# A change to a kernel

A Trainium2 kernel in Tile. Each change is traced through the code before it is run; then its result is given, and at the end why.

## The inputs

From the reference program:

~~~python
D_MODEL = 2048
BATCH = 1
SEQ = 256
DEPTH = 2
N_MIXERS = 2
N_CONV_LAYERS = (DEPTH + N_MIXERS - 1) // N_MIXERS
N_ATTN_LAYERS = DEPTH // N_MIXERS
CONV_WIDTH = 31
DIFF_HEADS = 8
DIFF_HEAD_DIM = D_MODEL // (2 * DIFF_HEADS)
DIFF_V_DIM = 2 * DIFF_HEAD_DIM
D_FF = 4 * D_MODEL
ROPE_THETA = 10000.0
Q_BLOCK = 128
DEEPNORM_ALPHA = (2.0 * DEPTH) ** 0.25
DEEPNORM_BETA = (8.0 * DEPTH) ** -0.25
LN_EPS = 1e-5
RMS_EPS = 1e-5
LAMBDA_PARAM_STD = 0.1
MAX_POS_OFFSET = 1024
kernel_name = "hybrid_conformer_conv_diff_attn_deepnorm_adaln"
~~~

The reference program's inputs, by name, type and shape:

~~~text
x: float32 [1, 256, 2048]
c: float32 [1, 2048]
positions: int32 [1, 256]
ada_w: float32 [2, 2048, 12288]
ada_b: float32 [2, 12288]
ln_mix_g: float32 [2, 2048]
ln_mix_b: float32 [2, 2048]
ln_ffn_g: float32 [2, 2048]
ln_ffn_b: float32 [2, 2048]
conv_pw1_w: float32 [1, 2048, 4096]
conv_pw1_b: float32 [1, 4096]
conv_dw_w: float32 [1, 31, 2048]
conv_dw_b: float32 [1, 2048]
conv_ln_g: float32 [1, 2048]
conv_ln_b: float32 [1, 2048]
conv_pw2_w: float32 [1, 2048, 2048]
conv_pw2_b: float32 [1, 2048]
attn_qkv_w: float32 [1, 2048, 6144]
attn_lq1: float32 [1, 128]
attn_lk1: float32 [1, 128]
attn_lq2: float32 [1, 128]
attn_lk2: float32 [1, 128]
attn_subln_g: float32 [1, 256]
attn_o_w: float32 [1, 2048, 2048]
mlp_w1: float32 [2, 2048, 8192]
mlp_b1: float32 [2, 8192]
mlp_w2: float32 [2, 8192, 2048]
mlp_b2: float32 [2, 2048]
~~~

## The kernel

This version passes the check below. Parts that the changes do not touch are left out, as marked.

~~~python
import math
from contextlib import ExitStack
import numpy as np
import concourse.bass as bass
import concourse.tile as tile
from concourse import mybir
from concourse._compat import with_exitstack
from concourse.masks import make_identity
F32 = mybir.dt.float32
F32R = mybir.dt.float32r
I32 = mybir.dt.int32
AF = mybir.ActivationFunctionType
ALU = mybir.AluOpType
AX = mybir.AxisListType
PSUM = bass.MemoryType.PSUM
P = 128
D = 2048
S = 256
NT = S // P
KC = D // P
DFF = 4 * D
NG = 512
CW = 31
PAD = CW - 1
HD = 128
DEPTH = 2
RES = (0, 1)
ROT = (2, 3)
# ... lines 29 to 35 stand in the diff
AHEAD = 4
POOL_LO = (3,)
U_WAIT = 2
POOL_LEAD = (1,2,3)
POOL_TAIL = (-1,-3)
GF_LOAD = 16
M2 = (196, 207)
M1 = (3,17)
LATE_AT = 7
GF_USE = (2,0,1,1)
ACT_B = (0, 2)
# ... lines 47 to 53 stand in the diff
N_RAW = 4
# ... lines 55 to 60 stand in the diff
LN_EPS = 1e-5
RMS_EPS = 1e-5
LAMBDA_INIT = 0.8 - 0.6 * math.exp(-0.3 * 1)
NEG = -1e30
SH_M, SC_M, G_M, SH_F, SC_F, G_F = range(6)
TWO_PI = 2.0 * math.pi
C1 = 6.28125
C2 = float(np.float32(np.floor((TWO_PI - C1) * 2.0 ** 21) / 2.0 ** 21))
C3 = float(np.float32(TWO_PI - C1 - C2))
MAGIC = 1.5 * 2.0 ** 23
PI_IN = 3.1415925
@with_exitstack
def trunk(
    ctx: ExitStack,
    tc: tile.TileContext,
    x, c, positions, ada_w, ada_b, ln_mix_g, ln_mix_b, ln_ffn_g, ln_ffn_b,
    conv_pw1_w, conv_pw1_b, conv_dw_w, conv_dw_b, conv_ln_g, conv_ln_b,
    conv_pw2_w, conv_pw2_b, attn_qkv_w, attn_lq1, attn_lk1, attn_lq2, attn_lk2,
    attn_subln_g, attn_o_w, mlp_w1, mlp_b1, mlp_w2, mlp_b2, inv_freq, out,
):
    nc = tc.nc
    const = ctx.enter_context(tc.tile_pool(name="const", bufs=1))
    big = ctx.enter_context(tc.tile_pool(name="big", bufs=1))
    wraw = ctx.enter_context(tc.tile_pool(name="wraw", bufs=N_RAW))
    wsp = ctx.enter_context(tc.tile_pool(name="wsp", bufs=N_SP))
    work = ctx.enter_context(tc.tile_pool(name="work", bufs=2))
    small = ctx.enter_context(tc.tile_pool(name="small", bufs=2))
    dram = ctx.enter_context(tc.tile_pool(name="dram", bufs=2, space=bass.MemoryType.DRAM))
    early = ExitStack()
    araw = early.enter_context(tc.tile_pool(name="araw", bufs=2))
    econv = early.enter_context(tc.tile_pool(name="econv", bufs=1))
    late = {}
    ps_mm = ctx.enter_context(tc.tile_pool(name="ps_mm", bufs=4, space=PSUM))
    ps_tp = [early.enter_context(tc.tile_pool(name="ps_tp", bufs=3, space=PSUM))]
    ps_ada = early.enter_context(tc.tile_pool(name="ps_ada", bufs=1, space=PSUM))
    def tp_tile(name):
        return ps_tp[0].tile([P, 512], F32, tag="tp", name=name)
    def mm_bank(name):
        return ps_mm.tile([P, NG], F32, tag="mm", name=name)
    ident = const.tile([P, P], F32, name="ident")
    make_identity(nc, ident)
    ones = const.tile([P, P], F32, name="ones")
    nc.gpsimd.memset(ones, 1.0)
    neg_half = const.tile([P, 1], F32, name="neg_half")
    nc.gpsimd.memset(neg_half, -0.5)
    def inv_sqrt(dst, src, n):
        nc.gpsimd.tensor_tensor(dst, src, neg_half.broadcast_to([P, n]), op=ALU.pow)
    def load_rows(rows_list, name, queue=None):
        rt = work.tile([P, P], F32, tag="S", name=f"rows_{name}", bufs=3)
        o = 0
        for r in rows_list:
            (queue or nc.scalar).dma_start(rt[o:o + r.shape[0], :], r)
            o += r.shape[0]
        return rt[:o, :]
    def as_cols(rt, name):
        n = rt.shape[0]
        pt = tp_tile(f"pt_{name}")
        nc.tensor.transpose(out=pt[:, :n], in_=rt, identity=ident[:n, :n])
# ... lines 119 to 145 stand in the diff
    nc.vector.tensor_tensor(cond, cond, cT, op=ALU.mult)
    condr = const.tile([P, KC, 32], F32, tag="early1", name="condr")
    nc.vector.tensor_copy(condr, cond.unsqueeze(2).broadcast_to([P, KC, 32]))
    z = big.tile([P, NT, D], F32, name="z")
    ticks, put_off, trailing = [0], [], []
    def defer(n, fn):
        put_off.append((ticks[0] + n, fn))
    def tick(n=1):
        ticks[0] += n
        due = [f for d, f in put_off if d <= ticks[0]]
        put_off[:] = [(d, f) for d, f in put_off if d > ticks[0]]
        for f in due:
            f()
        flush()
    def flush():
        while trailing:
            trailing.pop(0)()
    adab = []
    mods = {}
    def mod_tile(i, v):
        return const.tile([P, KC], F32, name=f"mod_{i}_{v}")
    def ada_raw(name, first):
        if first:
            n_raw[0] += 1
            if n_raw[0] % 4 in (3, 0):
                return ux[:, n_raw[0] % 4 // 3 * 2048:(n_raw[0] % 4 // 3 + 1) * 2048]
        return araw.tile([P, 2048], F32, tag="araw", name=name)
    n_raw = [0]
    ux = big.tile([P, 4096], F32, tag="uTh", name="conv_ux")
    def slice_tiles(i, v, f0, nf, first):
        n0, w = (v * KC + f0) * P, nf * P
        per = 2048 // w
        av = ada_w[i].rearrange("(kc p) n -> p kc n", p=P)
        def load(a):
            t = ada_raw(f"aw_{i}_{v}_{f0}_{a}", first)
            tv = t.rearrange("p (j n) -> p j n", n=w)
            nc.sync.dma_start(tv, av[:, per * a:per * (a + 1), n0:n0 + w])
            return tv
        return load, per, w
    def ada_slice_dve_steps(i, v, f0, nf, m, first=True):
        st = {}
        load, per, w = slice_tiles(i, v, f0, nf, first)
        def finish():
            pt = tp_tile(f"apt_{i}_{v}_{f0}")
            for f in range(nf):
                nc.tensor.matmul(pt[:, f:f + 1], lhsT=st["acc"][:, f * P:(f + 1) * P], rhs=ones[:, 0:1],
                                 start=True, stop=True)
            nc.vector.tensor_tensor(m[:, f0:f0 + nf], pt[:, :nf], adab[i][:, v * KC + f0:v * KC + f0 + nf],
                                    op=ALU.add)
            if f0 + nf == KC:
                mods[(i, v)] = m
        def step(a):
            wv = st.pop(a, None)
            if wv is None:
                wv = load(a)
            for kc in range(a * per, (a + 1) * per):
                if kc == 0 and w > NG:
                    pool, tag = ((econv, "acc0") if f0 == 0 else (work, "bc_gb"))
                    st["acc"] = pool.tile([P, 2 * NG], F32, tag=tag, name=f"aacc_{i}_{v}_{f0}", bufs=1)
                elif kc == 0:
                    st["acc"] = work.tile([P, NG], F32, tag="C", name=f"aacc_{i}_{v}_{f0}")[:, :w]
                if kc == 0:
                    nc.vector.tensor_scalar(st["acc"], wv[:, 0, :], cond[:, 0:1], None, ALU.mult)
# ... lines 209 to 211 left out
            if kc == KC - 1 and not first:
                defer(DVE_WAIT, finish)
        steps = [lambda a=a: step(a) for a in range(KC // per)]
        if first:
            return [lambda a=a: st.update({a: load(a)}) for a in range(KC // per)], steps, finish
        return steps
    def ada_slice_steps(i, v, f0, nf, m, first=False, apart=False):
        st = {}
        load, per, w = slice_tiles(i, v, f0, nf, first)
        def finish():
# ... lines 222 to 228 left out
            nc.vector.tensor_tensor(mf, mf, adab[i][:, v * KC + f0:v * KC + f0 + nf], op=ALU.add)
            if f0 + nf == KC:
                mods[(i, v)] = m
        def step(a):
# ... lines 233 to 241 left out
            if kc == KC - 1:
                st["rows"] = work.tile([P, NG], F32, tag="A", name=f"arow_{i}_{v}_{f0}")[:, :w]
                nc.scalar.copy(st["rows"], st["ps"])
                if not first:
                    defer(2, finish)
        steps = [lambda a=a: step(a) for a in range(KC // per)]
        if first:
            return [lambda a=a: st.update({a: load(a)}) for a in range(KC // per)], steps, finish
        if apart:
            return [lambda a=a: st.update({a: load(a)}) for a in range(KC // per)], steps
        return steps
    def ada_steps(i, v, q0=0, m=None):
        st = {}
        c0, nr = q0 * NG, 32 * (4 - q0)
        def step(kc):
            w = wraw.tile([P, 2048], F32, tag="raw", name=f"adaw_{i}_{v}_{kc}")[:, c0:]
# ... lines 258 to 264 left out
            if kc == KC - 1:
                st["m"] = m or mod_tile(i, v)
                def sums():
# ... lines 268 to 273 left out
                    defer(COL_WAIT, lambda: columns(rows))
                def columns(rows):
# ... lines 276 to 279 left out
                    for q in range(q0, 4):
                        nc.vector.tensor_tensor(st["m"][:, 4 * q:4 * q + 4],
                                                pt.rearrange("p (j n) -> p j n", j=4)[:, :, 32 * (q - q0)],
                                                adab[i][:, v * KC + 4 * q:v * KC + 4 * q + 4], op=ALU.add)
                    mods[(i, v)] = st["m"]
                defer(SUM_WAIT, sums)
# ... lines 286 to 308 left out
        assert all(iv in mods for iv in ivs), ivs
    def hT_pair(tag, name):
        hi = big.tile([P, KC, S], F32R, tag=tag + "h", name=name + "_hi")
        lo = big.tile([P, KC, S], F32R, tag=tag + "l", name=name + "_lo")
        return hi, lo
    def put_split(pair, c0, n, s0, ns, src, eng=None, trail=False):
# ... lines 315 to 317 left out
        nc.scalar.copy(h, src)
        def low():
            (eng or nc.vector).tensor_tensor(l, src, h.bitcast(F32), op=ALU.subtract)
        if trail:
            trailing.append(low)
        else:
            low()
    def to_featT(src, pair, mul, add, name, c2s):
        pts = {}
        for c2 in c2s:
            pts[c2] = tp_tile(f"{name}_t{c2}")
            for j in range(2):
                cc = 2 * c2 + j
                for t in range(NT):
                    nc.tensor.transpose(out=pts[c2][:, j * S + t * P: j * S + (t + 1) * P],
                                        in_=src[:, t, cc * P:(cc + 1) * P], identity=ident)
        def rest():
            for c2, pt in pts.items():
                h32 = work.tile([P, 2, S], F32, tag="B", name=f"{name}_h{c2}")
                for j in range(2):
                    cc = 2 * c2 + j
                    if j == 0:
                        nc.vector.tensor_scalar(h32[:, j, :], pt[:, j * S:(j + 1) * S],
                                                mul[:, cc:cc + 1], add[:, cc:cc + 1], ALU.mult, ALU.add)
                    else:
                        nc.scalar.activation(h32[:, j, :], pt[:, j * S:(j + 1) * S], AF.Identity,
                                             scale=mul[:, cc:cc + 1], bias=add[:, cc:cc + 1])
                put_split(pair, 2 * c2, 2, 0, S, h32)
        return rest
    def feat_t(src, pair, mul, add, t, name):
        def block(b):
            pt = tp_tile(f"{name}_t{t}{b}")
            h32 = work.tile([P, 4, P], F32, tag="B", name=f"{name}_h{t}{b}")
            for j in range(4):
                cc = 4 * b + j
                nc.tensor.transpose(out=pt[:, j * P:(j + 1) * P], in_=src[:, t, cc * P:(cc + 1) * P],
# ... lines 354 to 366 left out
    def load_raw(src, name):
        raw = wraw.tile([P, 2048], F32, tag="raw", name=f"w_{name}")[:, :src.shape[1] * NG]
        rv = raw.rearrange("p (a h n) -> p a h n", a=src.shape[1], h=src.shape[2])
        for h in range(src.shape[2]):
            raws["dma"] = nc.sync.dma_start(rv[:, :, h, :], src[:, :, h, :])
        return raw
    def split_raw(raw, name):
        parts = []
        per = 1024 // NG
        for q in range(raw.shape[1] // 1024):
            rq = raw[:, q * 1024:(q + 1) * 1024]
            hi = wsp.tile([P, 1024], F32R, tag="whi", name=f"wh_{name}_{q}")
# ... lines 379 to 385 left out
    def mm_parts(pss, pair, parts, kc0, first, last, ticking=True):
        hi, lo = pair
        for a, (wh, wl) in enumerate(parts):
            kc = kc0 + a
            for t in range(NT):
# ... lines 391 to 394 left out
                nc.tensor.matmul(pss[t], lhsT=xl, rhs=wh, start=False, stop=(kc == last))
            if a % 2 and ticking:
                tick()
    def group(pair, srcs, name, pump):
        pss = [mm_bank(f"{name}_ps{t}") for t in range(NT)]
        nk = sum(s.shape[1] for s in srcs)
        kc = 0
        for i, src in enumerate(srcs):
            parts = split_raw(load_raw(src, f"{name}_{i}"), f"{name}_{i}")
# ... lines 404 to 408 left out
    def add_group(key, pair, srcs, lead=False, tail=False, pump=None, start=None, pre_t=None, on_t=None,
# ... lines 410 to 415 left out
        per = srcs[0].shape[1]
        for blk in blocks:
# ... lines 418 to 420 left out
            jobs.append(dict(key=key, pair=pair, n=2 * len(blk), kc0=blk[0] * per, nk=per * len(srcs),
                             start=start if first else None, pre_t=pre_t if first else None, pre_done=False, prep=prep if first else None, on_t=on_t, bias=bias if first else None,
                             between=between if first else None))
            for i in blk:
                for q in range(2):
                    pool = ((lead and 2 * i + q in POOL_LEAD) or (tail and 2 * (i - len(srcs)) + q in POOL_TAIL)
                            or 2 * i + q in on_pool)
                    halves.append((f"{key}_{i}", srcs[i], q, pump, nc.gpsimd if pool else nc.vector))
    def fetch(n):
        while len(split) < min(n, len(halves)):
            name, src, q, pump, eng = halves[len(split)]
            if q == 0:
                raws["raw"] = wraw.tile([P, 2048], F32, tag="raw", name=f"w_{name}")
                raws["dma"] = nc.sync.dma_start(raws["raw"].rearrange("p (a n) -> p a n", a=src.shape[1]), src)
            rq = raws["raw"][:, q * 1024:(q + 1) * 1024]
            hi = wsp.tile([P, 1024], F32R, tag="whi", name=f"wh_{name}_{q}")
# ... lines 437 to 439 left out
            per = src.shape[1] // 2
            hv = hi.rearrange("p (a n) -> p a n", a=per)
            lv = lo.rearrange("p (a n) -> p a n", a=per)
            split.append([(hv[:, a, :], lv[:, a, :]) for a in range(per)])
            if q == 1 and pump is not None:
                pump()
    def run_jobs():
        banks, h = {}, 0
        for n, job in enumerate(jobs):
# ... lines 449 to 452 left out
            key, nk = job["key"], job["nk"]
            if job["kc0"] == 0:
                banks[key] = [mm_bank(f"{key}_ps{t}") for t in range(NT)]
            pss = banks[key]
            def half(j, t):
                steps = []
                kc0 = job["kc0"] + j * len(split[h])
                for a, (wh, wl) in enumerate(split[h + j]):
                    kc = kc0 + a
                    for tt in t:
# ... lines 463 to 467 left out
                        if kc == 0 and job["bias"] is not None:
                            for n, (sel, row) in enumerate(job["bias"]()):
# ... lines 470 to 474 left out
                        if kc == nk - 1 and job["on_t"] is not None:
                            steps.append(lambda tt=tt: job["on_t"](tt, pss[tt]))
                return steps
            if job["n"] == 2:
                for j in range(2):
# ... lines 480 to 482 left out
                    tick()
            else:
                fetch(h + 4)
                tail = []
                for t in range(NT):
                    if job["between"]:
                        job["between"](GF_USE[2 * t])
                    for j in range(4):
# ... lines 491 to 495 left out
                        if steps and t == 0:
                            tail = steps[0]() or []
                            nxt = jobs[n + 1] if n + 1 < len(jobs) else None
                            if nxt is not None and nxt["prep"] is not None:
                                tail.append(nxt["prep"])
# ... lines 501 to 518 left out
                        if j % 2:
                            tick()
# ... lines 521 to 539 left out
    def normalise(src, t, mv, rs, nb, js=range(4), on_act=False):
        for j in js:
            sl = slice(j * NG, (j + 1) * NG)
            if on_act:
                nc.scalar.activation(src[:, t, sl], src[:, t, sl], AF.Identity, scale=rs, bias=nb)
            else:
                nc.vector.tensor_scalar(src[:, t, sl], src[:, t, sl], mv[:, 0:1], rs, ALU.subtract, ALU.mult)
    def gate_bcast(m, name):
# ... lines 548 to 553 left out
        rows = work.tile([P, P], F32, tag="S", name=f"{name}_r", bufs=3)[:KC, :]
# ... lines 555 to 565 left out
    def base_x(g_row, b_row, name, first, step):
        def quarter(q):
            sl = slice(q * NG, (q + 1) * NG)
            gbr = work.tile([P, 2, NG], F32, tag="bc_gb", name=f"{name}_gb{q}", bufs=1)
            gr = bc_row(g_row[sl], f"{name}_g{q}", gbr[:, 0, :])
            if b_row is not None:
                br = bc_row(b_row[sl], f"{name}_b{q}", gbr[:, 1, :])
                nc.gpsimd.tensor_scalar(br, br, ALPHA, 0.0, ALU.mult, ALU.add)
            for t in range(NT):
                nc.gpsimd.tensor_tensor(z[:, t, sl], z[:, t, sl], gr, op=ALU.mult)
                if b_row is not None:
                    nc.gpsimd.tensor_tensor(z[:, t, sl], z[:, t, sl], br, op=ALU.add)
        for q in range(4):
            defer(first + step * q, lambda q=q: quarter(q))
    def base_bias(gb, b2, name, step, b_row=None):
        def quarter(q):
            sl = slice(q * NG, (q + 1) * NG)
            cst = bc_row(b2[sl], f"{name}_b2{q}")
            if b_row is not None:
                gbr = work.tile([P, 2, NG], F32, tag="bc_gb", name=f"{name}_br{q}", bufs=1)
                br = bc_row(b_row[sl], f"{name}_b{q}", gbr[:, 0, :])
                nc.gpsimd.tensor_scalar(br, br, ALPHA, 0.0, ALU.mult, ALU.add)
            nc.gpsimd.tensor_tensor(cst, cst, gb[:, sl], op=ALU.mult)
            if b_row is not None:
                nc.gpsimd.tensor_tensor(cst, cst, br, op=ALU.add)
            for t in range(NT):
                nc.gpsimd.tensor_tensor(z[:, t, sl], z[:, t, sl], cst, op=ALU.add)
        quarter(0)
        for q in range(1, 4):
            defer(step * q, lambda q=q: quarter(q))
    def add_gated(ps, gb, t, q, name):
        sl = slice(q * NG, (q + 1) * NG)
        tmp = work.tile([P, NG], F32, tag="C", name=name)
        nc.vector.tensor_tensor(tmp, ps, gb[:, sl], op=ALU.mult)
        nc.vector.tensor_tensor(z[:, t, sl], z[:, t, sl], tmp, op=ALU.add)
    def stats_tile(name):
        return [small.tile([P, 4, 6], F32, tag=f"st{t}", name=f"{name}_st{t}") for t in range(NT)]
    def h_scalars(g, b, sc, sh, scale, name):
        mul = small.tile([P, KC], F32, tag="hmul", name=f"{name}_mul", bufs=2)
        add = small.tile([P, KC], F32, tag="hadd", name=f"{name}_add", bufs=2)
        if g is None:
            nc.vector.tensor_scalar(mul, sc, 1.0, None, ALU.add)
            return mul, sh
        s1 = small.tile([P, KC], F32, tag="hs1", name=f"{name}_s1", bufs=2)
        nc.vector.tensor_scalar(s1, sc, 1.0, None, ALU.add)
        nc.vector.scalar_tensor_tensor(mul, g, 1.0 / scale, s1, ALU.mult, ALU.mult)
        nc.vector.tensor_tensor(add, b, s1, op=ALU.mult)
        nc.vector.tensor_tensor(add, add, sh, op=ALU.add)
        return mul, add
    UW = PAD + S + 1
    XW = 2 * UW - 3
    xs_buf = [ux[:, 0:4 * 2 * UW], econv.tile([P, 4 * 2 * UW], F32, name="conv_x")]
    xs_buf = [x_.rearrange("p (b s) -> p b s", b=4) for x_ in xs_buf]
    u_buf = [ux[:, (4 + i) * 2 * UW:(5 + i) * 2 * UW].rearrange("p (n s) -> p n s", n=2) for i in range(3)]
    vst = [small.tile([P, KC, 6], F32, tag=f"vst{t}", name=f"vst{t}", bufs=1) for t in range(NT)]
    pw1v = conv_pw1_w[0].rearrange("(kc p) (h n) -> p kc h n", p=P, h=2)
    def conv_done(ch, dst):
        def finish():
            pt = tp_tile(f"vt_{ch}")
            for t in range(NT):
                nc.tensor.transpose(out=pt[:, t * P:(t + 1) * P], in_=dst[:, t * P:(t + 1) * P],
                                    identity=ident)
            nc.scalar.copy(vtok[:, :, ch * P:(ch + 1) * P],
                           pt[:, :S].rearrange("p (t n) -> p t n", t=NT))
            for t in range(NT):
# ... lines 631 to 641 stand in the diff
                    nc.vector.tensor_copy(dst, src)
    def conv_taps(j):
        cs[j]["dg"] = dg = [[], []]
        for n in range(2):
            for hb in range(2):
                w = work.tile([P, 16, 32], F32, tag="CB"[n], name=f"conv_w_{j}_{n}_{hb}")
                nc.vector.tensor_tensor(
                    w, eye.unsqueeze(1).broadcast_to([P, 16, 32]),
                    wct[:, 2 * j + n, 4 * hb:4 * hb + 4].rearrange("p k b -> p (k b)").unsqueeze(2).broadcast_to([P, 16, 32]),
                    op=ALU.mult)
                dg[n].append(w)
    def conv_products(j, n):
        ch = 2 * j + n
        ps = tp_tile(f"cv_{ch}")
# ... lines 656 to 662 stand in the diff
        conv_done(ch, dst)
    n_conv = [0]
    def pump_conv():
        n_conv[0] += 1
        while 32 - len(dve_q) < ADA_T1 * n_conv[0] / (4 * (8 - len(RES + ROT))):
            pump_early(dve_q)
    def glu_copy(j, pss):
        cs[j]["ut"] = []
        for t in range(NT):
            u_t = work.tile([P, NG], F32, tag="A", name=f"utok_{j}_{t}")
            nc.scalar.copy(u_t, pss[t])
# ... lines 674 to 681 stand in the diff
        pa = tp_tile(f"pa_{j}")
        pg = tp_tile(f"pg_{j}")
        for cc in range(2):
            for t in range(NT):
                o = cc * S + t * P
                nc.tensor.transpose(out=pa[:, o:o + P], in_=ut[t][:, cc * P:(cc + 1) * P], identity=ident)
                nc.tensor.transpose(out=pg[:, o:o + P], in_=ut[t][:, 256 + cc * P:256 + (cc + 1) * P],
                                    identity=ident)
        nc.vector.memset(u[:, :, 0:PAD], 0.0)
        nc.vector.memset(u[:, :, UW - 1:], 0.0)
        for cc in range(2):
            ch = 2 * j + cc
            sg = work.tile([P, S], F32, tag="S", name=f"sg_{j}_{cc}", bufs=3)
            nc.scalar.activation(sg, pg[:, cc * S:(cc + 1) * S], AF.Sigmoid,
                                 bias=cv["pw1b"][:, KC + ch:KC + ch + 1], scale=1.0)
            nc.vector.scalar_tensor_tensor(u[:, cc, PAD:PAD + S], pa[:, cc * S:(cc + 1) * S],
                                           cv["pw1b"][:, ch:ch + 1], sg, ALU.add, ALU.mult)
    hT = hT_pair("hT", "h0")
    mul = small.tile([P, KC], F32, tag="hmul", name="h0_mul")
    m_sc, m_sh = mod_tile(0, SC_M), mod_tile(0, SH_M)
    pss0 = {g: [mm_bank(f"pw1_{g}_ps{t}") for t in range(NT)] for g in RES}
    accs = {g: [vtok[:, t, (ACC0 + r) * NG:(ACC0 + r + 1) * NG] for t in range(NT)] for r, g in enumerate(ROT)}
    wct = const.tile([P, KC, 8, 4], F32, name="wct")
# ... lines 705 to 715 stand in the diff
            nc.tensor.transpose(out=pt[:, j * 4 * CW:(j + 1) * 4 * CW], in_=taps[:, j * P:(j + 1) * P],
                                identity=ident[:4 * CW, :4 * CW])
        ptv = pt[:, :16 * CW].rearrange("p (j k q) -> p j k q", j=4, q=4)
        wcv = wct.rearrange("p (q j) k b -> p j k q b", j=4)
        for b in range(4):
            for r in range(4):
                n4 = (CW - r + 3) // 4
                dst = wcv[32 * r:32 * r + 32, :, :n4, :, b]
                src = ptv[32 * b:32 * b + 32, :, r::4, :]
                if b:
                    nc.scalar.copy(dst, src)
# ... lines 727 to 738 stand in the diff
    first_part = tc.manual_schedule(engines={engines.PE, engines.DVE, engines.Activation, engines.SP})
    first_part.__enter__()
    ada_load, ada_step, ada_end = [], [], []
    for f0, nf in SLICES:
        sc = ada_slice_dve_steps(0, SC_M, f0, nf, m_sc)
        sh = ada_slice_steps(0, SH_M, f0, nf, m_sh, True)
        for a in range(len(sc[0])):
# ... lines 746 to 752 stand in the diff
    def load_w():
        if n_w[0] < len(w_src):
            name, src = w_src[n_w[0]]
            w_raw.append((load_raw(src, name), name))
            n_w[0] += 1
    def split_w():
        if w_raw:
            w_parts.append(split_raw(*w_raw.pop(0)))
            load_w()
    def ada_pair(s):
        sc_step, sh_step = ada_step[s].pop(0)
        sc_step()
        sh_step()
        for _ in range(2):
            if ada_load:
                ada_load.pop(0)()
    def end_ada(s):
        f0, nf = SLICES[s]
        for f in ada_end[s]:
            f()
        nc.vector.tensor_scalar(mul[:, f0:f0 + nf], m_sc[:, f0:f0 + nf], 1.0, None, ALU.add)
        to_featT(z, hT, mul, m_sh, "h0", range(f0 // 2, (f0 + nf) // 2))()
    for _ in range(4):
        ada_load.pop(0)()
    for t in range(NT):
# ... lines 778 to 784 stand in the diff
    end_ada(0)
    for s, (f0, nf) in enumerate(SLICES):
        last = f0 + nf == KC
        nxt = [] if last else ada_step[s + 1]
        for n, g in enumerate(order[s]):
            split_w()
            pss = pss0[g] if g in RES else [tp_tile(f"pw1_{g}_{s}_ps{t}") for t in range(NT)]
            k0, k1 = (0, KC - 1) if g in RES else (f0, f0 + nf - 1)
            parts = w_parts.pop(0)
            if n == len(order[s]) - 1 and not last:
                mm_parts(pss, hT, parts[:nf // 2], f0, k0, k1, False)
                end_ada(s + 1)
                mm_parts(pss, hT, parts[nf // 2:], f0 + nf // 2, k0, k1, False)
            else:
                mm_parts(pss, hT, parts, f0, k0, k1, False)
                for _ in range(2 if n == 0 and len(nxt) > 2 else 1):
                    if nxt:
                        ada_pair(s + 1)
            if g in ROT:
                for t in range(NT):
                    if s == 0:
                        nc.scalar.copy(accs[g][t], pss[t])
                    else:
# ... lines 808 to 822 stand in the diff
    gate0 = {}
    def alpha_x(t, q):
        sl = slice(q * NG, (q + 1) * NG)
        nc.scalar.activation(z[:, t, sl], z[:, t, sl], AF.Copy, scale=ALPHA)
    bias0 = {}
    def pw2_bias():
        rows = work.tile([P, NG], F32, tag="bc_b2", name="pw2b", bufs=1)[0:4]
        with tc.issue_after(raws["dma"].ins):
            nc.sync.dma_start(rows, conv_pw2_b[0].rearrange("(q n) -> q n", n=NG))
        hl = work.tile([P, 2, NG], F32R, tag="X", name="pw2b_hl", bufs=3)[0:4]
        nc.scalar.copy(hl[:, 0, :], rows)
        nc.vector.tensor_tensor(hl[:, 1, :], rows, hl[:, 0, :].bitcast(F32), op=ALU.subtract)
        one = small.tile([4, 4], F32R, tag="one4", name="one4", bufs=1)
        nc.scalar.copy(one, ident[0:4, 0:4])
        bias0.update(hl=hl, one=one)
# ... lines 838 to 852 stand in the diff
                    f"pw1_{j}", pump_conv)
        glu_copy(j, pss)
        if j < 7:
            defer(1, lambda j=j: glu(j))
    conv_taps(7)
    glu(7)
    conv_shift(7)
    def fill(n):
        for _ in range(n):
            pump_early(pe_q)
            tick()
    warm = small.tile([P, 1], F32, tag="warm", name="warm", bufs=1)
# ... lines 865 to 876 stand in the diff
    for t in range(NT):
        nc.vector.bn_aggr(mv[:, t, :], vst[t])
    nc.vector.tensor_scalar(rs, mv[:, :, 1], LN_EPS, None, ALU.add)
    inv_sqrt(rs, rs, NT)
    nc.vector.scalar_tensor_tensor(nb, mv[:, :, 0], -1.0, rs, ALU.mult, ALU.mult)
    for q in range(4):
        for t in range(NT):
            normalise(vtok, t, mv[:, t, :], rs[:, t:t + 1], nb[:, t:t + 1], [q], on_act=(t == 1 and q != 3))
    fill(FILL[3])
    oT = hT_pair("hT", "swish")
    def swish(c2):
        pt = tp_tile(f"sw_{c2}")
        y = work.tile([P, 2, S], F32, tag="B", name=f"swy_{c2}")
        for j in range(2):
            cc = 2 * c2 + j
            for t in range(NT):
                nc.tensor.transpose(out=pt[:, j * S + t * P: j * S + (t + 1) * P],
                                    in_=vtok[:, t, cc * P:(cc + 1) * P], identity=ident)
        for j in range(2):
            cc = 2 * c2 + j
            nc.scalar.activation(y[:, j, :], pt[:, j * S:(j + 1) * S], AF.Silu,
                                 scale=cv["clng"][:, cc:cc + 1], bias=cv["clnb"][:, cc:cc + 1])
        put_split(oT, 2 * c2, 2, 0, S, y)
    for c2 in range(3):
        swish(c2)
        if c2 < 2:
            fill(FILL[4])
    for c2 in range(3, 8):
        defer(max(1, c2 - 3), lambda c2=c2: swish(c2))
    def ln_t(st, t, scale, name):
        d = {}
        def stats():
            d["m"] = ln_finish(st[t], scale, f"{name}{t}")
        def norm():
            mv, rs = d["m"]
            nb = ln_shift(mv, rs, f"{name}{t}")
            for j in range(4):
                normalise(z, t, mv, rs, nb, [j], on_act=j in ACT_Q)
        return [stats, norm]
    def out_proj(pair, w2d, gate, name, pump, at_end, start=None, hold=False, on_pool=((),) * 4, bias=None):
        st = stats_tile(name)
        def on_t(q):
            def fn(t, ps):
                add_gated(ps, gate["gb"], t, q, f"{name}_g{q}{t}")
                nc.vector.bn_stats(st[t][:, q, :], z[:, t, q * NG:(q + 1) * NG])
                if q == 3:
                    return at_end(st, t)
            return fn
        def add(q, **kw):
            add_group(f"{name}_{q}", pair, wtiles(w2d, 0, KC, q * NG), tail=(q == 3), pump=pump,
                      start=start if q == 0 else None, on_t=on_t(q), on_pool=on_pool[q],
                      bias=bias and bias(q), **kw)
        for q in range(4):
            if not hold:
                add(q)
            elif q < 2:
                add(q, only=range(3))
        if hold:
            add(0, only=[3])
            add(1, only=[3])
            add(2)
            add(3)
# ... lines 939 to 960 left out
    def mlp(i, ln_g, ln_b, gcol, bcol, pump, at_end, start=None, mid=None):
# ... lines 962 to 983 left out
        def begin_w2(q):
            if q == 0:
                defer(4, start_gate)
        for q in range(4):
            for g in range(4):
                n0 = q * D + g * NG
                def on_t1(t, ps, q=q, g=g, n0=n0):
                    us = work.tile([P, NG], F32, tag="A", name=f"us_{i}_{q}_{g}_{t}")
                    nc.scalar.copy(us, ps)
                    uT = cur["uT"]
                    def rest():
# ... lines 995 to 1000 left out
                        nc.vector.tensor_tensor(r, pt.rearrange("p (a n) -> p a n", a=4),
                                                cv["b1c"][:, f0:f0 + 4].unsqueeze(2).broadcast_to([P, 4, P]), op=ALU.add)
                        nc.vector.scalar_tensor_tensor(r, r, 0.0, r, ALU.max, ALU.mult)
                        put_split(uT, g * 4, 4, t * P, P, r, trail=True)
                    defer(U_WAIT, rest)
# ... lines 1006 to 1020 left out
    def begin_late():
        pump_early(dve_q, 100)
        pump_early(pe_q, 100)
        while not all(iv in mods for iv in [(0, SC_F), (0, SH_F)]):
            tick()
        defer(LATE_AT, close_early)
# ... lines 1027 to 1029 left out
        ps_tp[0] = ctx.enter_context(tc.tile_pool(name="ps_tp2", bufs=4, space=PSUM))
# ... lines 1031 to 1044 left out
    mlp(0, ln_mix_g[0], ln_mix_b[0], cv["lnc"][:, 0:16], cv["lnc"][:, 16:32], pump_slow,
        lambda st, t: ln_t(st, t, ALPHA, "lna"), start=begin_late, mid=lambda: attn_tables())
    at = {}
    def attn_tables():
# ... lines 1049 to 1056 left out
        at.update(cos=rope[:, 0], sinP=rope[:, 1], sinN=rope[:, 2])
        def positions_f():
            nc.vector.tensor_copy(posf, posi)
        def angles(t, which, dst):
            ang = work.tile([P, 64], F32, tag="S", name=f"ang{t}{which}", bufs=3)
            nc.vector.tensor_scalar(ang, ivf, posf[:, t:t + 1], None, ALU.mult)
            kk = work.tile([P, 64], F32, tag="S", name=f"kk{t}_{which}", bufs=3)
# ... lines 1064 to 1066 left out
            rr = work.tile([P, 64], F32, tag="S", name=f"rr{t}_{which}", bufs=3)
# ... lines 1068 to 1073 left out
            nc.scalar.activation(dst[:, t, :], rr, AF.Sin)
        def negative():
            for t in range(NT):
                nc.vector.tensor_scalar(at["sinN"][:, t, :], at["sinP"][:, t, :], -1.0, None, ALU.mult)
        lrow = work.tile([P, 4, HD], F32, tag="bc_gb", name="lrow", bufs=1)[0:1]
        for n, v in enumerate((attn_lq1, attn_lk1, attn_lq2, attn_lk2)):
# ... lines 1080 to 1084 left out
        at["lam"] = const.tile([P, 1], F32, name="lam")
        def lam_sums():
            lpr = work.tile([P, 2, HD], F32, tag="S", name="lpr", bufs=3)[0:1]
# ... lines 1088 to 1093 left out
        def lam_all():
            plam = tp_tile("plam")
            nc.tensor.matmul(plam[:, 0:1], lhsT=ones[0:1, :], rhs=lam1, start=True, stop=True)
            nc.scalar.copy(at["lam"], plam[:, 0:1])
        at["mask"] = const.tile([P, 2 * P], F32, name="mask")
        nc.gpsimd.memset(at["mask"], 0.0)
        nc.gpsimd.affine_select(out=at["mask"], in_=at["mask"], pattern=[[-1, 2 * P]], compare_op=ALU.is_ge,
                                fill=NEG, base=P, channel_multiplier=1)
        steps = [positions_f]
        for t in range(NT):
            steps += [lambda t=t: angles(t, 0.0, at["sinP"]), lambda t=t: angles(t, 0.25, at["cos"])]
        steps += [negative, lam_sums, lam_one, lam_all]
        for n, f in enumerate(steps):
            defer(4 + 3 * n, f)
    sc1 = {}
    def begin_attn():
        sc1["hT"] = hT_pair("hT", "ha")
        sc1["oT"] = hT_pair("uT", "attno")
        base_x(ln_ffn_g[0], ln_ffn_b[0], "basea", 6, 5)
    def prep_attn():
        need((1, SC_M), (1, SH_M))
        sc1["mul"], sc1["add"] = h_scalars(cv["lnc"][:, 32:48], cv["lnc"][:, 48:64], mods[(1, SC_M)], mods[(1, SH_M)],
# ... lines 1116 to 1123 left out
    def rope_evac(nm, g, kv):
        def on_t(t, ps):
            ph = ps.rearrange("p (h d) -> p h d", h=4)
            p1 = work.tile([P, 4, P], F32, tag="A", name=f"rp1_{nm}{g}{t}")
            nc.vector.tensor_tensor(p1.rearrange("p h (b d) -> p (h b) d", b=2),
                                    ps.rearrange("p (h d) -> p h d", d=64),
                                    at["cos"][:, t, :].unsqueeze(1).broadcast_to([P, 8, 64]), op=ALU.mult)
            p2 = work.tile([P, 4, P], F32, tag="B", name=f"rp2_{nm}{g}{t}")
            nc.vector.tensor_tensor(p2[:, :, 0:64], ph[:, :, 64:128],
                                    at["sinN"][:, t, :].unsqueeze(1).broadcast_to([P, 4, 64]), op=ALU.mult)
            nc.vector.tensor_tensor(p2[:, :, 64:128], ph[:, :, 0:64],
                                    at["sinP"][:, t, :].unsqueeze(1).broadcast_to([P, 4, 64]), op=ALU.mult)
            nc.vector.tensor_tensor(p1, p1, p2, op=ALU.add)
            def rest():
# ... lines 1138 to 1140 left out
                if t == 0:
                    kv[nm] = work.tile([P, 4, S], F32, tag="X", name=f"{nm}T_{g}", bufs=3)
                nc.scalar.copy(kv[nm][:, :, t * P:(t + 1) * P], pt.rearrange("p (h n) -> p h n", h=4))
            defer(3, rest)
        return on_t
    def unit(g, hh, qb, kv):
# ... lines 1147 to 1149 left out
        def s1():
# ... lines 1151 to 1157 left out
            sm = work.tile([P, 2, S], F32, tag="C", name=f"{nm}_sm")
            nc.vector.tensor_tensor(
                sm[:, :, :kend], spv[:, :, :kend],
                at["mask"][:, 2 * P - kend:].unsqueeze(1).broadcast_to([P, 2, kend]), op=ALU.add)
# ... lines 1162 to 1169 left out
        def s1b():
# ... lines 1171 to 1173 left out
            nc.vector.tensor_scalar(sm[:, 1, :kend], sm[:, 1, :kend], rz[:, 1:2], at["lam"], ALU.mult, ALU.mult)
            nc.vector.scalar_tensor_tensor(sm[:, 0, :kend], sm[:, 0, :kend], rz[:, 0:1],
                                           sm[:, 1, :kend], ALU.mult, ALU.subtract)
        def s2():
# ... lines 1178 to 1182 left out
            aT = work.tile([P, S], F32, tag="R", name=f"{nm}_aT", bufs=3)
            nc.scalar.copy(aT[:, :kend], ap_[:, :kend])
            d["aT"] = aT
        def s3():
            aT, vs = d["aT"], kv["v"]
            op = tp_tile(f"{nm}_o")
            for kb in range(qb + 1):
                nc.tensor.matmul(op[:, :256], lhsT=aT[:, kb * P:(kb + 1) * P],
                                 rhs=vs[:, kb, hh * 256:(hh + 1) * 256],
                                 start=(kb == 0), stop=(kb == qb))
            on = work.tile([P, 256], F32, tag="S", name=f"{nm}_on", bufs=3)
# ... lines 1194 to 1199 left out
        def s4():
# ... lines 1201 to 1206 left out
            for e in range(2):
                nc.vector.tensor_scalar(o32[:, e, :], po[:, e * P:(e + 1) * P], cv["subg"][:, e:e + 1],
# ... lines 1209 to 1213 left out
    for g in range(4):
# ... lines 1215 to 1221 left out
        def start_units(g=g, kv=kv):
            units = [unit(g, hh, qb, kv) for hh in range(2) for qb in range(NT)]
            for u, stages in enumerate(units):
                for stage, at_ticks in zip(stages, plan[g == 3]):
                    defer(at_ticks[u], stage)
# ... lines 1227 to 1232 left out
    out_proj(lambda: sc1["oT"], attn_o_w[0], gate1, "wo", pump_slow, lambda st, t: ln_t(st, t, ALPHA, "lnm1"),
             start=lambda: defer(2, start_gate1), hold=True)
    fin = {}
    def last_ln(st, t):
        if t == 0:
            fin["gb"] = big.tile([P, 2, D], F32, tag="hTh", name="fin")
            nc.sync.dma_start(fin["gb"][:, 0, :], ln_ffn_g[1].partition_broadcast(P))
            nc.sync.dma_start(fin["gb"][:, 1, :], ln_ffn_b[1].partition_broadcast(P))
# ... lines 1241 to 1261 left out
    mlp(1, ln_mix_g[1], ln_mix_b[1], cv["lnc"][:, 64:80], cv["lnc"][:, 80:96], pump_slow, last_ln)
    run_jobs()
    tick(20)
    early_ve.__exit__(None, None, None)
    early_pe.__exit__(None, None, None)
_INS = ['x', 'c', 'positions', 'ada_w', 'ada_b', 'ln_mix_g', 'ln_mix_b', 'ln_ffn_g', 'ln_ffn_b',
        'conv_pw1_w', 'conv_pw1_b', 'conv_dw_w', 'conv_dw_b', 'conv_ln_g', 'conv_ln_b',
        'conv_pw2_w', 'conv_pw2_b', 'attn_qkv_w', 'attn_lq1', 'attn_lk1', 'attn_lq2', 'attn_lk2',
        'attn_subln_g', 'attn_o_w', 'mlp_w1', 'mlp_b1', 'mlp_w2', 'mlp_b2']
def kernel(**inputs):
# ... lines 1272 to 1278 left out
    for name in _INS + ["inv_freq"]:
        a = np.ascontiguousarray(inputs[name])
        arrays[f"in_{name}_dram"] = a
        args.append(nc.dram_tensor(f"in_{name}_dram", a.shape, mybir.dt.from_np(a.dtype),
                                   kind="ExternalInput").ap())
    args.append(nc.dram_tensor("out_dram", (1, S, D), F32, kind="ExternalOutput").ap())
# ... lines 1285 to 1288 left out
~~~

## The check

Each version is built for the chip and then run in the instruction-level simulator with its race detector on. The run must end, and the outputs must be finite and agree with the reference within bounds. A version can fail by a data race, a semaphore race, a deadlock, NaN or inf, wrong values, a read of memory that it has not written, or a refusal by the build. The simulator fills memory that was never written with NaN and refuses most reads of bytes that still belong to an earlier tile. Tile gives a tile its slot at its first write; tiles of one tag take their slots in the order in which the code first writes them, while other ready work may be reordered; a deadlock over slots is found when the kernel is built.

## Change 1, to the kernel above

~~~diff
--- before.py
+++ after.py
@@ -29,7 +29,7 @@
 ACC0 = 2
 SLICES = ((0, 2), (2, 4), (6, 4), (10, 4), (14, 2))
 ADA_T1 = 24
-FILL = (3,2,2,1,0)
+FILL = (4,2,2,2,1)
 ADA_MLP = 66
 ADA_WO = 8
 ADA_T2 = 16
@@ -47,7 +47,8 @@
 ACT_Q = (0,2)
 END = ((2, 3), (0,), (1,), (3,), (0, 1, 2), ())
 CV_AT = 1
-OV_AT = 2
+OV_AT = 1
+OV_USE = 5
 SUM_WAIT = 4
 COL_WAIT = 1
 POOL_T2 = ((5,),(2,5),(2,5),())
@@ -55,6 +56,7 @@
 N_SP = 4
 SHIFT = ("act", "act", "act", "dve")
 SHIFT_END = ("act", "dve", "act", "dve")
+GLU_AT = (1, 5)
 CONV_AT = (3, 7, 11, 15, 19, 23, 28)
 DVE_WAIT = 3
 ALPHA = (2.0 * DEPTH) ** 0.25
@@ -119,27 +121,21 @@
         ct = const.tile([P, n], F32, name=f"cols_{name}")
         nc.vector.tensor_copy(ct, pt[:, :n])
         return ct
-    def rows_to_cols(rows_list, name, queue=None):
-        return as_cols(load_rows(rows_list, name, queue), name)
     def vec_rows(v):
         return v.rearrange("(n p) -> n p", p=P)
     c_rows = load_rows([vec_rows(c[0])], "c", nc.sync)
     adab0_rows = load_rows([vec_rows(ada_b[0])], "adab0")
-    conv_rows = load_rows([vec_rows(conv_pw1_b[0]), vec_rows(conv_dw_b[0]),
-                           vec_rows(conv_ln_g[0]), vec_rows(conv_ln_b[0])], "conv")
     vtok = big.tile([P, NT, D], F32, tag="uTl", name="vtok")
     taps = vtok[:4 * CW, 0, :NG]
     nc.scalar.dma_start(taps, conv_dw_w[0].rearrange("k (q c) -> (k q) c", q=4))
-    late_rows = {}
-    for n, (name, vs) in enumerate((("adab1", [ada_b[1]]), ("b1", [mlp_b1[0], mlp_b1[1]]), ("subg", [attn_subln_g[0]]),
-                                    ("ln", [ln_mix_g[0], ln_mix_b[0], ln_ffn_g[0], ln_ffn_b[0], ln_mix_g[1],
-                                            ln_mix_b[1]]))):
+    small_rows = {}
+    def load_small(n, name, vs):
         o = 0
         for v in vs:
             r = vec_rows(v)
-            nc.scalar.dma_start(vtok[o:o + r.shape[0], 1, n * P:(n + 1) * P], r)
+            nc.sync.dma_start(vtok[o:o + r.shape[0], 1, n * P:(n + 1) * P], r)
             o += r.shape[0]
-        late_rows[name] = vtok[:o, 1, n * P:(n + 1) * P]
+        small_rows[name] = vtok[:o, 1, n * P:(n + 1) * P]
     cT = as_cols(c_rows, "c")
     cond = const.tile([P, KC], F32, name="cond")
     nc.scalar.activation(cond, cT, AF.Sigmoid)
@@ -631,11 +627,12 @@
                 nc.vector.bn_stats(vst[t][:, ch, :], vtok[:, t, ch * P:(ch + 1) * P])
         defer(1, finish)
     cs = [{} for _ in range(8)]
-    def conv_shift(j):
+    turn = {j: n for n, j in enumerate(ROT + RES + tuple(range(len(RES + ROT), 8)))}
+    def conv_shift(j, bs=range(4)):
         u = cs[j]["u"].rearrange("p n s -> p (n s)")
-        for b in range(4):
+        for b in bs:
             for r in range(4):
-                dst, src = xs_buf[j % 2][32 * r:32 * r + 32, b, :XW], u[32 * b:32 * b + 32, r:r + XW]
+                dst, src = xs_buf[turn[j] % 2][32 * r:32 * r + 32, b, :XW], u[32 * b:32 * b + 32, r:r + XW]
                 if (SHIFT_END if j == 7 else SHIFT)[(r - b) % 4] == "act":
                     nc.scalar.copy(dst, src)
                 else:
@@ -656,7 +653,7 @@
         for k4 in range(8):
             for b in range(4):
                 nc.tensor.matmul(ps[32 * b:32 * b + 32, :S], lhsT=cs[j]["dg"][n][k4 // 4][:, (k4 % 4) * 4 + b, :],
-                                 rhs=xs_buf[j % 2][:, b, n * UW + 4 * k4:n * UW + 4 * k4 + S],
+                                 rhs=xs_buf[turn[j] % 2][:, b, n * UW + 4 * k4:n * UW + 4 * k4 + S],
                                  start=(k4 == 0), stop=(k4 == 7))
         dst = work.tile([P, S], F32, tag="S", name=f"vpe_{ch}", bufs=3)
         nc.scalar.activation(dst, ps[:, :S], AF.Identity, bias=cv["dwb"][:, ch:ch + 1])
@@ -674,8 +671,8 @@
             cs[j]["ut"].append(u_t)
     def glu(j):
         ut = cs[j]["ut"]
-        if j < len(u_buf):
-            u = u_buf[j]
+        if turn[j] < len(u_buf):
+            u = u_buf[turn[j]]
         else:
             u = work.tile([P, 2, UW], F32, tag="X", name=f"u_{j}", bufs=3)
         cs[j]["u"] = u
@@ -705,11 +702,9 @@
     eye = const.tile([P, 32], F32, name="eye")
     cv = {}
     def conv_vectors():
-        convc = as_cols(conv_rows, "conv")
-        pw1b = convc[:, 0:32]
-        dwb = convc[:, 32:48]
-        clng = convc[:, 48:64]
-        clnb = convc[:, 64:80]
+        convc = as_cols(small_rows["conv"], "conv")
+        cv.update(pw1b=convc[:, 0:32], dwb=convc[:, 32:48], clng=convc[:, 48:64], clnb=convc[:, 64:80])
+    def tap_columns():
         nc.gpsimd.memset(wct, 0.0)
         pt = tp_tile("wct_p")
         for j in range(4):
@@ -727,12 +722,11 @@
                 else:
                     nc.vector.tensor_copy(dst, src)
         nc.vector.tensor_reduce(eye, ident.rearrange("p (r c) -> p c r", c=32), axis=AX.X, op=ALU.add)
-        cv.update(pw1b=pw1b, dwb=dwb, clng=clng, clnb=clnb)
     def other_vectors():
-        adab.append(as_cols(late_rows["adab1"], "adab1"))
-        lnc = as_cols(late_rows["ln"], "ln")
-        b1c = as_cols(late_rows["b1"], "b1")
-        subg = as_cols(late_rows["subg"], "subg")
+        adab.append(as_cols(small_rows["adab1"], "adab1"))
+        lnc = as_cols(small_rows["ln"], "ln")
+        b1c = as_cols(small_rows["b1"], "b1")
+        subg = as_cols(small_rows["subg"], "subg")
         nc.vector.tensor_scalar(subg, subg, 1.0 - LAMBDA_INIT, None, ALU.mult)
         cv.update(lnc=lnc, b1c=b1c, subg=subg)
     engines = mybir.EngineType
@@ -746,7 +740,7 @@
             ada_load.extend([sc[0][a], sh[0][a]])
         ada_step.append([(sc[1][a], sh[1][a]) for a in range(len(sc[0]))])
         ada_end.append((sc[2], sh[2]))
-    order = [tuple(g for gs in zip(ROT, RES) for g in gs)] * (len(SLICES) - 1) + [RES + ROT]
+    order = [tuple(g for gs in zip(ROT, RES) for g in gs)] * (len(SLICES) - 1) + [ROT + RES]
     w_src = [(f"pw1_{g}_{s}", pw1v[:, f0:f0 + nf, :, g * 256:(g + 1) * 256])
              for s, (f0, nf) in enumerate(SLICES) for g in order[s]]
     w_raw, w_parts, n_w = [], [], [0]
@@ -778,7 +772,9 @@
         nc.sync.dma_start(z[:, t, :], x[0, t * P:(t + 1) * P, :])
     for _ in range(N_RAW):
         load_w()
+    load_small(0, "conv", [conv_pw1_b[0], conv_dw_b[0], conv_ln_g[0], conv_ln_b[0]])
     adab.append(as_cols(adab0_rows, "adab0"))
+    tap_columns()
     while ada_step[0]:
         ada_pair(0)
     split_w()
@@ -808,15 +804,17 @@
                         nc.vector.tensor_tensor(accs[g][t], accs[g][t], pss[t], op=ALU.add)
                 cs[g]["ut"] = accs[g]
             elif last:
+                glu(order[s][n - 2])
                 glu_copy(g, pss)
-            if last and n in (1, 2):
-                glu(RES[n - 1])
-                conv_shift(RES[n - 1])
         if s == CV_AT:
             conv_vectors()
         if s == OV_AT:
-            other_vectors()
-    conv_taps(RES[0])
+            load_small(1, "adab1", [ada_b[1]])
+            load_small(2, "b1", [mlp_b1[0], mlp_b1[1]])
+        if s == OV_AT + 1:
+            load_small(3, "ln", [ln_mix_g[0], ln_mix_b[0], ln_ffn_g[0], ln_ffn_b[0], ln_mix_g[1], ln_mix_b[1]])
+            load_small(0, "subg", [attn_subln_g[0]])
+    conv_taps(ROT[0])
     first_part.__exit__(None, None, None)
     early_pe = tc.manual_schedule(engines={engines.PE})
     early_pe.__enter__()
@@ -838,15 +836,19 @@
     for n in range(8):
         defer(10 + 2 * n, lambda n=n: alpha_x(n % 2, n // 2))
     n_first = len(RES + ROT)
-    for j, at in enumerate(CONV_AT):
-        if j in ROT:
-            defer(at - 9, lambda j=j: glu(j))
-        if j >= len(RES):
-            defer(at - 5 if j < 6 else at - 2, lambda j=j: conv_shift(j))
+    pairs = sorted(turn, key=turn.get)
+    conv_shift(pairs[0])
+    for n in range(2, n_first):
+        defer(GLU_AT[n - 2], lambda j=pairs[n]: glu(j))
+    defer(OV_USE, other_vectors)
+    for n, at in enumerate(CONV_AT):
+        j = pairs[n]
+        for b in range(4 if n else 0):
+            defer(max(1, at - 5) + b if n < 6 else at - 2 + b // 2, lambda j=j, b=b: conv_shift(j, [b]))
         defer(at, lambda j=j: conv_products(j, 0))
         defer(at + 2, lambda j=j: conv_products(j, 1))
-        if j + 1 < len(CONV_AT):
-            defer(at + 2, lambda j=j: conv_taps(j + 1))
+        if n + 1 < len(CONV_AT):
+            defer(at + 2, lambda j=j, n=n: conv_taps(pairs[n + 1]))
     defer(29, pw2_bias)
     for j in range(n_first, 8):
         pss = group(hT, [pw1v[:, i:i + 4, :, j * 256:(j + 1) * 256] for i in range(0, KC, 4)],
@@ -865,12 +867,12 @@
     nc.scalar.activation(warm, ones[:, 0:1], AF.Silu)
     fill(FILL[0])
     conv_products(7, 0)
+    conv_products(7, 1)
     fill(FILL[1])
-    conv_products(7, 1)
     need((0, G_M))
     gate0["gb"] = gate_bcast(mods[(0, G_M)], "gb0")
+    tick(10)
     fill(FILL[2])
-    tick(10)
     mv = small.tile([P, NT, 2], F32, tag="cmv", name="cln_mv", bufs=1)
     rs = small.tile([P, NT], F32, tag="crs", name="cln_rs", bufs=1)
     nb = small.tile([P, NT], F32, tag="cnb", name="cln_nb", bufs=1)
~~~

### Trace

**Step 1. The hunks in order.**
- FILL grows. OV_AT becomes 1; OV_USE=5 and GLU_AT=(1,5) are new.
- `rows_to_cols`, `conv_rows` and `late_rows` go. `load_small` brings rows on `nc.sync` into `vtok[:o, 1, n*P:(n+1)*P]`.
- `turn` is new. `conv_shift` takes `bs`; `xs_buf` and `u_buf` are indexed by `turn[j]`.
- `conv_vectors` is cut in two; `tap_columns` runs before the first `ada_pair`. `other_vectors` reads `small_rows` and is deferred.
- The last slice's order becomes ROT+RES; the glu calls move.
- CONV_AT is scheduled by `pairs`, with one shift block per tick for n = 1 to 5.
- At the end, `conv_products(7, 1)` moves up, and `tick(10)` precedes `fill(FILL[2])`.

**Step 2. Turn values.** ROT+RES+4..7 gives turn {2:0, 3:1, 0:2, 1:3, 4:4, 5:5, 6:6, 7:7}, so `pairs` is [2,3,0,1,4,5,6,7]. `u_buf` has 3 entries, for j = 2, 3, 0; j=1 and 4..7 take tag "X". UW=287, so xs_buf[0] is ux columns 0..2295 and the u buffers are 2296..2869, 2870..3443 and 3444..4017, inside 4096. These are disjoint.

**Step 3. Does a shift overwrite an xs buffer still to be read?** A group gives 2 ticks for each of 4 sources, 8 ticks in all.
- j=2 (xs0): shift before the groups, products at ticks 3 and 5.
- j=3 (xs1): shift 2..5, products 7, 9.
- j=0 (xs0): shift 6..9, after 5; products 11, 13.
- j=1 (xs1): shift 10..13, after 9; products 15, 17.
- j=4 (xs0): shift 14..17, products 19, 21.
- j=5 (xs1): shift 18..21, products 23, 25.
- j=6 (xs0): `at - 2 + b // 2` gives 26,26,27,27; products 28, 30.
- j=7 (xs1): shift after tick 32.

Each rewrite follows the last read in code order, and Tile orders the rest.

**Step 4. Is every u written before its shift?** `glu(2)` and `glu(3)` run in the last slice. `glu(0)` is at tick 1 (shift at 6) and `glu(1)` at 5 (shift at 10). `glu(4)` comes at 9 (14), `glu(5)` at 17 (18), `glu(6)` at 25 (26). The memsets of columns 0..29 and 286, with the write to 30..285, fill all of u. The shift reads up to column 573 of 574. No unwritten byte appears.

**Step 5. Weights for the taps.** At tick 5, `conv_products(2, 1)` is put off before `conv_taps(3)`, and `tick` keeps insertion order. Tags C and B have two slots each, two tiles per n, so the new taps follow the old products. The chain repeats up to j=6; `conv_taps(7)` comes at tick 32, after 30.

**Step 6. vtok regions.** `taps` is t=0, columns 0..511, rows 0..123. The small rows are t=1, columns 0..511. `accs` use columns 1024..2047. `conv_done` writes columns 512..1023 for j=2,3 first, and 0..255 for j=0 only after tick 11. `other_vectors` reads the rows at tick 5, earlier in code. `conv_done` for j=4 reaches column 1024 at tick 20, long after `glu(2)` and `glu(3)` read the accumulators. The row regions survive their reads.

**Step 7. Who writes each small row before its read?** "conv" is loaded after the four `load_w()` calls and read at s==1: 32+16+16+16=80 rows, columns 0:32, 32:48, 48:64, 64:80, as sliced. "adab1" (96 rows) and "b1" (128) load at s==1. "ln" (96) and "subg" (2) load at s==2. "subg" reuses slot n=0 after `conv_vectors` has transposed the conv rows, a tracked WAR. All four names exist by tick 5. The first `glu` needs `pw1b` in slice 4, set at s==1. `adab[1]` appears only at tick 5; whether a layer-1 step could read it sooner lies in left-out lines. The queue of 32 `dve_q` steps fits layer 0's G_M and SC_F; `begin_late` demands SC_F and SH_F.

**Step 8. `tap_columns` moved earlier.** It reads `taps`, whose DMA is issued on `nc.scalar` near the top, and `ident`, and writes `wct` and `eye`, all defined by then. The call precedes every other writer of those taps. 4*124=496 columns fit the 512-column bank.

**Step 9. Last slice.** For order (2,3,0,1), `w_src` is built from the same `order`, so weights match. At n=2 `order[s][0]`=2 and at n=3 `order[s][1]`=3 have `ut` set. ROT takes two of the three tp slots, released by the DVE adds; pa and pg follow. PSUM stays 4+3+1=8 banks.

**Step 10. Tag "A", two slots.** `glu_copy(0)` fills both with utok_0_0 and utok_0_1. `glu_copy(1)` needs them again, yet `glu(0)`, their reader, now comes at tick 1 of group 4. Is there a cycle? In the earlier code `glu_copy(1)` also preceded `glu(0)`, but there PE reached the transposes directly.

Now PE, in manual order, first runs two parts of group 4. Those need two mm banks, freed by `glu_copy(0)`, and split weights. The engines of `split_raw` are in left-out lines; if the hi part is a ScalarE copy, it is traced after `glu_copy(1)`. But `first_part.__exit__` ends manual order on ScalarE before group 4, and only PE stays manual. The two copies of `glu_copy(1)` are the last ScalarE work in that block (`conv_taps` is DVE). Ready ScalarE work may then pass the waiting copy, so the split, the two parts and the transposes can proceed and free the slots. A cycle arises only if ScalarE work after the block is held behind it, which no printed line states. This stays an open risk rather than a finding.

**Step 11. tp slots at ticks 1 to 5.** `glu(0)` needs pa and pg after pa_3 and pg_3, whose sigmoids precede `glu_copy(1)` on ScalarE, so those slots are released independently of the blocked copy. `other_vectors` takes tp tiles, each drained by a DVE copy. These close.

**Step 12. The tail.** Before `need((0, G_M))` there are now 4+2=6 fills instead of 5. Both products of j=7 come before, and their `finish` is due within one tick. `bn_aggr` follows `tick(10)`, so every `vst` column is written. More fills empty `pe_q` sooner and add ticks; `begin_late` already pumps 100 times, so an empty queue is tolerated.

**Step 13. Weighing.** Indices, buffers and tick order agree everywhere traced. The riskiest new access is the second use of tag "A" by `glu_copy(1)` ahead of `glu(0)`; the `first_part.__exit__` line before group 4 is what should let ScalarE go round it. If that fails, the build would report a deadlock over slots. The forecast is a pass, with deadlock as the main alternative.

Verdict before the run: it passes the check (chance of passing: 66 in 100).

### Result

The version passed the check. It also gave the right result on a Trainium2 chip.

## Why change 1 passed

A near version deadlocked:

~~~text
DeadlockException: Deadlock detected!
Tile u_6_2516 (needed by I-2527, InstMemset from kernel.py::687) is waiting for a slot of tag 'X' of pool 'work' (bufs=3); all of that tag's slots are held by u_1_1423, u_4_1700, u_5_2116.
Tile utok_1_0_1187 (needed by I-1188, InstTensorCopy from kernel.py::670) is waiting for a slot of tag 'A' of pool 'work' (bufs=2); all of that tag's slots are held by utok_0_0_1153, utok_0_1_1155.
Tile pg_0_1271 (needed by I-1273, InstMatmult from kernel.py::685) is waiting for a slot of tag 'tp' of pool 'ps_tp' (bufs=3); all of that tag's slots are held by pa_0_1270, pa_3_1191, pg_3_1192.
[cut]
~~~

From that version to this one:

~~~diff
--- before.py
+++ after.py
@@ -805,7 +805,6 @@
                 cs[g]["ut"] = accs[g]
             elif last:
+                glu(order[s][n - 2])
                 glu_copy(g, pss)
-            if last and n >= len(ROT):
-                glu(order[s][n - 2])
         if s == CV_AT:
             conv_vectors()
~~~

The place most likely to break is the last slice. `glu_copy(1)` needs both slots of tag 'A' while `utok_0_0` and `utok_0_1` hold them until the transposes of `glu(0)`, a tick into group 4. Those transposes need `pa_0` and `pg_0`, hence tp slots still taken by `pa_3` and `pg_3`. The line that keeps this right is `glu(order[s][n - 2])` standing before `glu_copy(g, pss)`. The sigmoids of `glu(3)`, which read `pg_3`, then come ahead of the waiting copy on ScalarE, which `first_part` keeps in written order. DVE follows them and frees `pa_3`, so `glu(0)` gets its slots and releases 'A'.

The near version calls `glu_copy` first. Its message shows `utok_1_0` waiting on 'A', and `pg_0` waiting on 'tp' held by `pa_0`, `pa_3`, `pg_3`: the sigmoids of `glu(3)` sit behind the blocked copy, and the ring closes. The `u_6` line is likely downstream. The rule, that a held copy blocks later work in manual order, comes from the code's `manual_schedule` and the message. The near build gave no program for a chip.

The trace in hindsight. The forecast was right. Step 11 decided it: `pa_3` and `pg_3`, "whose sigmoids precede `glu_copy(1)` on ScalarE". Step 10 found the tag 'A' wait, and step 13 credited `first_part.__exit__` for it; the near version has that same line and deadlocked, so the exit alone does not protect. Step 10 rested on the left-out engines of `split_raw`, step 7 on the left-out contents of `dve_q` and the layer-1 steps that read `adab[1]`, and step 12 on the left-out `pe_q`. The pass settles that no slot cycle arises in this version and that `adab[1]` at tick 5 is early enough here.

To carry over. When a change delays the reader of a full tag past a manually ordered block, list what that reader's own tiles wait for. Check that the work freeing those slots is written before, not after, the copy that must wait.
